# One transformer layer: two feed-forward blocks around a mixed-attention block

A Trainium2 kernel in Tile, and a series of changes to it. Each change is traced through the code, then its result is given.

The layer runs on tiles of 128 partitions by 1024 tokens, and in most matmuls each float32 operand is split into a float32r high part and a remainder so that three matmul products sum in PSUM. The feed-forward blocks and `mixer_out` use `seven`, which replaces eight block products by seven, with VectorE and GpSimd forming the sums of blocks. `mixer_in` makes projections, index scores and the relative-position bias, `latent` attends for eight heads in four pairs, and `project` stores sixteen gate tiles in DRAM that `mixer_out` later loads. DMAs on the sync queue move weights and intermediates; waits come from the tracked accesses of each tile, and slots of a tag are reused after a tile's last reader. `_InOrder` adds ordering-only edges, and `weave` traces `latent` whole before tying the gate matmuls to marks taken from it.

## The inputs

The reference program's inputs, by name, type and shape:

~~~text
x: float32 [1, 1024, 1024]
p: float32 [1, 1, 1024, 256]
ffn1_norm: float32 [1, 1024]
ffn1_w_in: float32 [1, 1024, 5632]
ffn1_w_out: float32 [1, 2816, 1024]
mix_norm: float32 [1, 1024]
mix_w_in: float32 [1, 1024, 6872]
gla_alpha_w: float32 [1, 16, 512]
gla_alpha_b: float32 [1, 512]
gla_out_norm: float32 [1, 1024]
gla_w_out: float32 [1, 1024, 1024]
ckv_norm: float32 [1, 128]
dsa_w_out: float32 [1, 1024, 1024]
rel_bias: float32 [32, 8]
mix_w_out: float32 [1, 1024, 1024]
ffn2_norm: float32 [1, 1024]
ffn2_w_in: float32 [1, 1024, 5632]
ffn2_w_out: float32 [1, 2816, 1024]
ple_norm: float32 [1, 1024]
ple_w_gate: float32 [1, 1024, 1024]
ple_w_proj: float32 [1, 256, 1024]
final_norm: float32 [1024]
~~~

## The kernel

This version passes the check below. Parts that the changes do not touch are left out, as marked.

~~~python
import math
from contextlib import ExitStack
import numpy as np
import concourse.bass as bass
import concourse.tile as tile
from concourse import mybir
F32 = mybir.dt.float32
FR = mybir.dt.float32r
U8 = mybir.dt.uint8
I32 = mybir.dt.int32
AF = mybir.ActivationFunctionType
ALU = mybir.AluOpType
AX = mybir.AxisListType
NOSYNC = mybir.DependencyInfo(mybir.DependencyClass.NoSync, mybir.DependencyReason.DATA)
PSUM = bass.MemoryType.PSUM
DRAM = bass.MemoryType.DRAM
P = 128
T = 1024
KD = 8
NF = 22
KP = KD // 2
FP = NF // 2
ROLE = (0, 2, 1, 3)
SETS = [(ROLE[r], list(range(r))) for r in (1, 2, 3)]
SETS += [(ROLE[k % 4], list(range(k, k + 4))) for k in range(FP - 4)]
SETS += [(ROLE[k % 4], list(range(k, FP))) for k in (FP - 3, FP - 1, FP - 2, FP - 4)]
EARLY = 3
TURN = [(i + 3) % FP for i in range(FP)]
PLAIN = 3
EPS = 1e-6
TOPK_PACE = 8.4
EARLY_FILL = 8
LEAD = 3
AFTER = 3
H = 4
LEVELS = (1, 2, 4, 8, 16, 32, 64)
AH = 8
SCALE = 128.0 ** -0.5
LOW31 = 2 ** 31 - 1
TINY = 2.0 ** -126
SIGNED = 6
TOPK_ROUND = 5.0
FUTURE = -2.0e38
NEG = -1.0e30
SEVEN = (1, 6, 7, 5, 4, 2, 3)
BLOCK = {1: 0, 2: 1, 4: 2, 5: 3, 6: 4, 7: 5, 3: 6}
G1, GM, G2, GP, GF, GO = (8 * i for i in range(6))
GAB, GCK, NG = 48, 52, 53
MISC, IQ, DKV, GQ, GK, GV, DQ, GR, GT = 0, 1, 5, 6, 10, 14, 22, 30, 38
def F(ap):
    return ap.bitcast(F32)
class Layer:
    def __init__(self, tc, a):
        self.tc, self.nc, self.a = tc, tc.nc, a
        self.pe, self.anchors = None, []
        self.te, self.ve, self.ac, self.pl = (_InOrder(tc, getattr(tc.nc, e)) for e in ("tensor", "vector", "scalar", "gpsimd"))
    def pool(self, name, bufs=1, side=None, space=None):
        kw = {}
        if space is not None:
            kw["space"] = space
        if space is not DRAM:
            kw["reuse_waits"] = "tile"
        if side is not None:
            kw["side"] = side
        cm = self.tc.tile_pool(name=name, bufs=bufs, **kw)
        return cm
    def unit(self, pool, tag, name, dtype=F32, bufs=None, shape=(P, T)):
        kw = {} if bufs is None else {"bufs": bufs}
        return pool.tile(list(shape), dtype, tag=tag, name=name, **kw)
    def banks(self, **tags):
        if self.pe is not None:
            self.pe.close()
        self.pe = ExitStack()
        self.pp = self.pe.enter_context(self.pool("ps" + "".join(tags), space=PSUM))
        self.tags = tags
        self.turn = {"d": 0, "s": 0}
    def psum(self, shape, dtype, tag=None, name=None):
        if tag in self.tags:
            return self.pp.tile(shape, dtype, tag=tag, name=name, bufs=self.tags[tag])
        more = {"d": "e", "s": "t"}[tag]
        own = {"d": 2, "s": 1}[tag]
        n = own + self.tags.get(more, 0)
        i = self.turn[tag]
        self.turn[tag] = (i + 1) % n
        if i < own:
            return self.pg.tile(shape, dtype, tag=tag, name=name, bufs=own)
        return self.pp.tile(shape, dtype, tag=more, name=name, bufs=self.tags[more])
    def weight(self, src, kt, small=None, ac=None, eng=None):
        nc = self.nc
        def tile_(tag, dtype):
            if small is not None:
                return small.tile([P, kt * P], dtype, tag="m", name=tag)
            return self.wp.tile([P, kt * P], dtype, tag=tag, name=tag, bufs=2)
# ... lines 94 to 96 left out
        wl = tile_("wl", FR)
        (ac or nc.scalar).activation(wh, raw, AF.Copy)
        (eng or self.weng).tensor_tensor(wl, raw, F(wh), op=ALU.subtract)
        return wh, wl
    def dense(self, src, kt, xs, w=None, halves=(0, 1), te=None, mid=None):
        te = te or self.nc.tensor
        wh, wl = w or self.weight(src, kt)
        ps = {h: self.psum([P, 512], F32, tag="d", name="pd") for h in halves}
        for k in range(kt):
            xh, xl = xs[k]
            ks = slice(k * P, (k + 1) * P)
            if te is self.te and self.anchors:
                te.last = self.anchors.pop(0) or te.last
            for w, moving in ((wh, (xh, xl)), (wl, (xh,))):
                for h in halves:
                    hs = slice(h * 512, h * 512 + 512)
                    for x in moving:
                        te.matmul(ps[h], w[:, ks], x[:, hs],
                                         start=(k == 0 and w is wh and x is xh),
                                         stop=(k == kt - 1 and w is wl))
            if mid is not None and k == kt - 3:
                next(mid, None)
        return [(slice(h * 512, h * 512 + 512), ps[h]) for h in halves]
    def split(self, src, pool, tag, gain=None, ac=None, eng=None):
        ac, eng = ac or self.nc.scalar, eng or self.nc.vector
        xh = pool.tile([P, T], FR, tag=tag, name="xh")
        xl = pool.tile([P, T], FR, tag=tag, name="xl")
        if gain is None:
            ac.activation(xh, src, AF.Copy)
            eng.tensor_tensor(xl, src, F(xh), op=ALU.subtract)
        else:
            g = self.gains[:, gain:gain + 1]
            ac.activation(xh, src, AF.Copy, scale=g)
            eng.scalar_tensor_tensor(xl, src, g, F(xh), op0=ALU.mult, op1=ALU.subtract)
        return xh, xl
    def rfactor(self, ss, n, out, direct=True, c0=0, c1=8):
        for _ in self.rsteps(ss, n, out, self.nc.tensor, direct, c0, c1):
            pass
    def rsteps(self, ss, n, out, te, direct=True, c0=0, c1=8):
        nc = self.nc
        nb = c1 - c0
        r = self.rp.tile([P, 8], F32, tag="r8", name="r8", bufs=2)[:, :nb]
# ... lines 139 to 158 left out
        rt = self.rp.tile([P, P], F32, tag="rt", name="rt", bufs=1)
        nc.vector.tensor_copy(rt[:nb, :], pt[:nb, :P])
        row = self.dr.tile([nb, P], F32, name="d_r")
# ... lines 162 to 164 left out
    def sums7(self, src, plain):
        nc = self.nc
        raw = self.wp.tile([P, 8, P], F32, tag="wr", name="wr", bufs=2)
        nc.sync.dma_start(raw[:, :4, :].rearrange("p a b -> p (a b)"), src)
        if not plain:
            a21, a11, a12, a22, s1, s2, s3, s4 = (raw[:, i, :] for i in range(8))
            add, sub = ALU.add, ALU.subtract
            for o, x, y, op in ((s1, a21, a22, add), (s2, s1, a11, sub), (s3, a11, a21, sub), (s4, a12, s2, sub)):
                self.pl.tensor_tensor(o, x, y, op=op)
        return raw, slice(0, 4) if plain else slice(1, 8)
    def split7(self, raw, use):
        nc = self.nc
        n = use.stop - use.start
        wh = self.wp.tile([P, n, P], FR, tag="wh", name="wh", bufs=2)
        wl = self.wp.tile([P, n, P], FR, tag="wl", name="wl", bufs=2)
        self.ac.activation(wh, raw[:, use, :], AF.Copy)
        self.ve.tensor_tensor(wl, raw[:, use, :], F(wh), op=ALU.subtract)
        return wh, wl
    def seven(self, w, xs, ps, first, last):
        wh, wl = w
        for p in SEVEN:
            i, x = BLOCK[p], xs[p]
            for ww, half in ((wh, 0), (wh, 1), (wl, 0)):
                self.te.matmul(ps[p], ww[:, i, :], x[:, half * 512:half * 512 + 512],
                                      start=first and ww is wh and half == 0, stop=last and ww is wl)
    def begin(self, steps):
        raws = [self.sums7(*steps[i]) for i in range(2)]
        ready = [self.split7(*r) for r in raws]
        return [self.sums7(*steps[2])], ready
    def part(self, src, pool, tag, eng, ac=None):
        o = pool.tile([P, T], FR, tag=tag, name="xo")
        (ac or self.ac).activation(o[:, :512], src, AF.Copy)
        eng.tensor_tensor(o[:, 512:], src, F(o[:, :512]), op=ALU.subtract)
        return o
    def diffs(self, pool, b1, b2, *eng):
        lo, hi = slice(0, 512), slice(512, 1024)
        t1, t2, t3, t4 = (pool.tile([P, 512], F32, tag="m", name="m") for _ in range(4))
        for e, o, x, y in zip(eng, (t1, t3, t2, t4), (b1[:, hi], b2[:, hi], b2[:, hi], b2[:, lo]),
                              (b1[:, lo], b1[:, hi], t1, t2)):
            e.tensor_tensor(o, x, y, op=ALU.subtract)
        return t1, t2, t3, t4
    def load(self, pool, src, *tiles):
        b = []
        for j in tiles:
            t = pool.tile([P, T], F32, tag="t", name="b")
            self.nc.sync.dma_start(t, src[j])
            b.append(t)
        return b
    def combine(self, ps, pool):
        m1, u2, u3 = (pool.tile([P, 512], F32, tag="m", name="m") for _ in range(3))
        self.ac.activation(m1, ps[1], AF.Copy)
        self.ve.tensor_tensor(u2, m1, ps[6], op=ALU.add)
        self.ve.tensor_tensor(u3, u2, ps[7], op=ALU.add)
        return m1, u2, u3
    def outputs(self, ps, pool, g, u):
        lo, hi = slice(0, 512), slice(512, 1024)
        m1, u2, u3 = self.combine(ps, pool)
        for o, x, p in ((u[:, hi], u3, 5), (g[:, hi], u2, 5), (u[:, lo], u3, 4), (g[:, lo], m1, 2),
                        (g[:, hi], g[:, hi], 3)):
            self.ve.tensor_tensor(o, x, ps[p], op=ALU.add)
    def ffn(self, hs, xs, R, w_in, w_out, gain, gain2, d, pool, xa, follow):
# ... lines 226 to 234 left out
        def ahead():
            ready.append(self.split7(*raws.pop(0)))
            if steps[self.at:]:
                raws.append(self.sums7(*steps[self.at]))
                self.at += 1
        def m():
            return pool.tile([P, 512], F32, tag="m", name="m")
        def sums(b1, b2, eng):
            return self.diffs(pool, b1, b2, self.ve, self.pl, eng, self.pl)
        def load(src, *tiles):
            return self.load(pool, src, *tiles)
        def early(kp):
            b = []
            for j in (2 * kp, 2 * kp + 1):
                t = pool.tile([P, T], F32, tag="t", name="xs")
                self.ve.scalar_tensor_tensor(t, hs[j], self.gains[:, gain + j:gain + j + 1], R,
                                               op0=ALU.mult, op1=ALU.mult)
                nc.sync.dma_start(d["xn"][j], t)
                b.append(t)
            t1, t2, t3, t4 = sums(*b, self.pl)
            nc.sync.dma_start(d["t4"][kp], t4)
            yield
            xin[kp] = {p: self.part(t, pool, "xb", self.ve) for p, t in ((6, t2), (7, t3), (5, t1))}
        def late(kp):
            b1, b2 = load(d["xn"], 2 * kp, 2 * kp + 1)
            t4 = m()
            nc.sync.dma_start(t4, d["t4"][kp])
            for p, t in ((1, b1[:, lo]), (4, t4), (2, b2[:, lo]), (3, b2[:, hi])):
                xin[kp][p] = self.part(t, xa, "x", self.pl if p > 3 else self.ve)
        def parts(i, *todo):
            for p, t in todo:
                ops.setdefault(i, {})[p] = self.part(t, *((xa, "x") if p < 5 else (pool, "xb")), self.ve)
# ... lines 267 to 291 left out
        def banks(keys):
            return {p: self.psum([P, 512], F32, tag="d", name="pd") for p in keys}
        for f in range(NF):
            for kp in range(KP):
# ... lines 296 to 317 left out
                if kp == KP - 1:
                    g = pool.tile([P, T], F32, tag="t", name="g")
                    u = pool.tile([P, T], F32, tag="t", name="u")
# ... lines 321 to 377 left out
    def norm(self, hs, xs_pool, gain, tpool, ordered):
# ... lines 379 to 382 left out
        R = self.unit(self.rp, "R", "R", bufs=1)
        def take(j):
            xs.append(self.split(hs[j], xs_pool, "x", gain + j, ac, ve))
            ss = parts[j % 2]
            if j < 2:
                ac.activation(ss, hs[j], AF.Square)
            else:
                sq = self.unit(tpool, "t", "sq")
                ac.activation(sq, hs[j], AF.Square)
                (ve if j % 2 or j > 3 else pl).tensor_tensor(ss, ss, sq, op=ALU.add)
            if j == KD - 1:
                ve.tensor_tensor(parts[0], parts[0], parts[1], op=ALU.add)
        return xs, take, R, self.rsteps(parts[0], T, R, self.te)
    def run(self):
# ... lines 397 to 404 left out
        for nm, n in (("h", 8), ("q", 4), ("k", 4), ("v", 8), ("sgr", 8), ("dq", 8), ("gate", 16),
                      ("og", 8), ("od", 8), ("hid", NF), ("xn", KD)):
            d[nm] = [dr.tile([P, T], F32, name=f"d_{nm}{i}") for i in range(n)]
        d["t4"] = [dr.tile([P, 512], F32, name=f"d_t4{i}") for i in range(KP)]
        d["ts"] = [dr.tile([P, T], F32, name=f"d_ts{i}") for i in range(2 * EARLY)]
        d["dkv"] = dr.tile([P, T], F32, name="d_dkv")
        d["bias"] = dr.tile([P, AH, 256], F32, name="d_bias")
        d["rel"] = dr.tile([AH, 384], F32, name="d_rel")
# ... lines 413 to 419 left out
        self.gains = cp.tile([P, NG], F32, name="gains")
# ... lines 421 to 427 left out
        self.ident = cp.tile([P, P], F32, name="ident")
        nc.sync.dma_start(self.ident, a["consts"][:, 0:128])
        self.ones = cp.tile([P, P], F32, name="ones")
        nc.vector.memset(self.ones, 1.0)
        self.mhalf = cp.tile([P, 8], F32, name="mhalf")
        nc.vector.memset(self.mhalf, -0.5)
        xs, take, R, rs = self.norm(hs, xp, G1, fp, False)
        for j in range(KD):
            take(j)
        xs, R, rs = self.ffn(hs, xs, (R, rs), a["w1i"], a["w1o"], G1, GM, d, fp, xp, (a["wm"][MISC], a["wm"][IQ]))
        for j in range(KD):
            nc.sync.dma_start(d["h"][j], hs[j])
        ef.close()
        self.banks(e=2, t=3)
        ek = ExitStack()
        mk = ek.enter_context(self.pool("mk"))
        em = ExitStack()
        mv = em.enter_context(self.pool("mv", side="right"))
        self.mixer_in(xs, (R, rs), d, mk, mv)
        self.banks(qk=3, pv=1, t=1)
        ea = ExitStack()
        at = ea.enter_context(self.pool("at"))
        gates = [(GT + i, d["gate"][i], AF.Sigmoid) for i in range(16)]
        self.weave(self.latent(d, at), self.project(gates[:16 - AFTER], xs, R, mv, te=self.te), 16 - AFTER)
        ea.close()
        ek.close()
        ey = ExitStack()
        yp = ey.enter_context(self.pool("y", bufs=16))
        hp = ey.enter_context(self.pool("h2"))
        og, first = self.linear_parts(d, yp, hp)
        self.te.last = self.marks[-1]
        for _ in self.project(gates[16 - AFTER:], xs, R, mv, te=self.te):
            pass
        em.close()
        ex.close()
        self.banks(e=5)
        self.weng = nc.vector
        ef = ExitStack()
        fp = _Tagged(ef.enter_context(self.pool("f2")), {"xb": 12, "t": 4, "m": 7})
        hs, xs, R, rs = self.mixer_out(d, og, first, yp, hp, fp)
        xs, R, rs = self.ffn(hs, xs, (R, rs), a["w2i"], a["w2o"], G2, GP, d, fp, yp, (a["wpg"][0], a["wpg"][1]))
        pxs = []
        for j in range(2):
            pj = self.unit(fp, "t", "pj")
            nc.sync.dma_start(pj, a["pT"][j])
            pxs.append(self.split(pj, fp, "xb"))
        ss = self.unit(fp, "xb", "ss")
        Rf = self.unit(fp, "xb", "Rf")
        for half in range(2):
            cs = slice(half * 512, half * 512 + 512)
            def pair(n, **kw):
                (_, pg), = self.dense(a["wpg"][n], KD, xs, halves=(half,), **kw)
                (_, pp), = self.dense(None, 2, pxs, w=self.weight(a["wpp"][n], 2, fp), halves=(half,))
                return pp, pg
# ... lines 482 to 486 left out
            for n in range(KD):
# ... lines 488 to 497 left out
                else:
                    nc.scalar.activation(g, h, AF.Square)
                    nc.vector.tensor_tensor(ss[:, cs], ss[:, cs], g, op=ALU.add)
            self.rfactor(ss, T, Rf, c0=4 * half, c1=4 * half + 4)
            for n in range(KD):
                h = hs[n][:, cs]
                nc.vector.scalar_tensor_tensor(h, h, self.gains[:, GF + n:GF + n + 1], Rf[:, cs],
                                               op0=ALU.mult, op1=ALU.mult)
                nc.sync.dma_start(a["out"][n][:, cs], h)
        ef.close()
        ey.close()
        ew.close()
        self.pe.close()
        es.close()
    def weave(self, first, second, n):
        self.marks = []
        for _ in first:
            pass
        end, m = len(self.marks), (n - LEAD) * KD
        spread = [None if i < 0 else self.marks[i] for i in (int(i * end / m) - EARLY_FILL for i in range(m))]
        self.anchors = [None] * (LEAD * KD) + spread
        for _ in second:
            pass
    def mixer_in(self, xs, R, d, mk, mv):
        nc, a = self.nc, self.a
        wm = a["wm"]
        R, rs = R
        cm = mk.tile([P, P], F32, name="cm")
        nc.sync.dma_start(cm, a["consts"][:, 256:384])
        self.m1 = mk.tile([P, 256], F32, name="m1")
        nc.sync.dma_start(self.m1, a["consts"][:, 384:640])
        eg = ExitStack()
        mi = eg.enter_context(self.pool("mi"))
        ei = ExitStack()
        mx = ei.enter_context(self.pool("mx"))
        def proj(i, **kw):
            return self.dense(wm[i], KD, xs, **kw)
        first = [proj(MISC, te=self.te, w=self.first.pop(0))]
        next(rs)
        first.append(proj(IQ, te=self.te, w=self.first.pop(0), mid=rs))
        self.weng = nc.gpsimd
        self.misc = misc = mi.tile([P, T], F32, name="misc")
        for hs, pm in first[0]:
            nc.vector.tensor_tensor(misc[:, hs], pm, R[:, hs], op=ALU.mult)
        zero = mv.tile([P, T], F32, tag="ev", name="zero", bufs=2)
        nc.vector.memset(zero, 0.0)
        kst = mx.tile([P, T], FR, name="kst")
        kz0 = mx.tile([P, T], FR, name="kz0")
        kz1 = mx.tile([P, T], FR, name="kz1")
        klo = mx.tile([P, T], FR, tag="rl", name="klo", bufs=2)
# ... lines 548 to 555 left out
        iw = mx.tile([P, 8, 8], F32, name="iw")
        sc = [None, None] + [mk.tile([P, (b + 1) * P], F32, name=f"sc{b}") for b in range(2, 8)]
        self.sc = sc
        def index_query(n):
            q = mv.tile([P, T], F32, tag="ev", name="iq", bufs=2)
            for hs, pq in proj(IQ + n) if n else first[1]:
                nc.vector.tensor_tensor(q[:, hs], pq, R[:, hs], op=ALU.mult)
            qh = [mx.tile([P, T], FR, tag="qh", name="qh", bufs=4) for _ in range(2)]
            ql = mx.tile([P, T], FR, tag="ql", name="ql", bufs=2)
            nc.scalar.activation(qh[0][lo], q[lo], AF.Copy)
            nc.scalar.activation(qh[1][hi], q[hi], AF.Copy)
            nc.vector.tensor_tensor(ql[lo], q[lo], F(qh[0][lo]), op=ALU.subtract)
            nc.vector.tensor_tensor(ql[hi], q[hi], F(qh[1][hi]), op=ALU.subtract)
            nc.sync.dma_start(F(qh[0][hi]), F(qh[0][lo]))
            nc.sync.dma_start(F(qh[1][lo]), F(qh[1][hi]))
            return qh, ql
        def index_score(n, qh, ql):
            for b in range(2, 8):
                nk = (b + 1) * P
                bs = slice(b * P, (b + 1) * P)
                for i in range(2):
                    h = 2 * n + i
                    cols = [(c, min(c + 512, nk)) for c in range(0, nk, 512)]
                    if b == 4:
                        cols = [(0, 384), (384, 640)]
                    pss = [self.psum([P, 512], F32, tag="s", name="psc") for _ in cols]
                    for (c0, c1), ps in zip(cols, pss):
                        nc.tensor.matmul(ps[:, :c1 - c0], qh[i][:, bs], kst[:, c0:c1], start=True, stop=False)
                    for (c0, c1), ps in zip(cols, pss):
                        nc.tensor.matmul(ps[:, :c1 - c0], ql[:, bs], (kz0, kz1)[i][:, c0:c1], start=False, stop=True)
                    r = mx.tile([P, T], F32, tag="rl", name="relu", bufs=2)
                    for (c0, c1), ps in zip(cols, pss):
                        nc.scalar.activation(r[:, c0:c1], ps[:, :c1 - c0], AF.Relu)
                    w = iw[:, b, h:h + 1]
                    if h == 0:
                        nc.vector.tensor_scalar(sc[b], r[:, :nk], w, None, op0=ALU.mult)
                    else:
                        nc.vector.scalar_tensor_tensor(sc[b], r[:, :nk], w, sc[b], op0=ALU.mult, op1=ALU.add)
        self.near_bias(d, mx)
        iq = [index_query(0)]
        for g in range(2):
            pt = self.psum([P, 4, P], F32, tag="s", name="ptr")
            for c in range(4):
                b = g * 4 + c
                nc.tensor.transpose(pt[:, c, :], misc[:, b * P:(b + 1) * P], self.ident)
            nc.vector.tensor_scalar(iw[:, g * 4:g * 4 + 4, :], pt[:, :, 96:104], 8.0 ** -0.5, 64.0 ** -0.5,
                                    op0=ALU.mult, op1=ALU.mult)
        for n in range(1, 4):
            iq.append(index_query(n))
            index_score(n - 1, *iq[n - 1])
        dkv = mv.tile([P, T], F32, tag="ev", name="dkv", bufs=2)
# ... lines 607 to 610 left out
        ei.close()
        rounds = self.topk(sc, cm, mv)
        todo = []
        for h in range(H):
# ... lines 615 to 633 left out
    def topk(self, sc, cm, mv):
# ... lines 635 to 637 left out
        def small(name, dtype=F32):
            return mv.tile([P, 6], dtype, name=f"k_{name}")
# ... lines 640 to 642 left out
        junk = [mv.tile([P, T], U8, name=f"k_junk{i}") for i in range(2)]
# ... lines 644 to 664 left out
        def update(bit, signed):
            c = slice(SIGNED - 2, 6) if signed else slice(0, SIGNED - 2)
            ve.tensor_tensor(t[:, c], s[:, c], thr[:, c], op=ALU.is_ge)
            ve.tensor_scalar(inc[:, c], t[:, c], -2.0 ** 31 if bit == 31 else 2.0 ** bit, None, op0=ALU.mult)
            ve.tensor_tensor(key[:, c], key[:, c], inc[:, c], op=ALU.bitwise_or)
            if bit == 31:
                ve.tensor_scalar(flip[:, c], key[:, c], 31, None, op0=ALU.arith_shift_right)
                ve.tensor_scalar(flip[:, c], flip[:, c], LOW31, None, op0=ALU.bitwise_xor)
                ve.tensor_scalar(flip[:, c], flip[:, c], LOW31 if signed else -2 ** 31, None,
                                 op0=ALU.bitwise_and if signed else ALU.bitwise_or)
# ... lines 675 to 710 left out
        for b in bl:
            n, c = (b + 1) * P, slice(b - 2, b - 1)
            le = junk[:, :n]
            eq, cum = (mv.tile([P, T], F32, tag="ev", name=nm, bufs=2)[:, :n] for nm in ("eq", "cum"))
# ... lines 715 to 722 left out
    def project(self, todo, xs, R, mv, te=None):
        nc = self.nc
        for w, dst, kind in todo:
            z = mv.tile([P, T], F32, tag="ev", name="z", bufs=2)
            for hs, pz in self.dense(self.a["wm"][w], KD, xs, te=te):
                nc.scalar.activation(z[:, hs], pz, AF.Copy, scale=SCALE if kind == "q" else 1.0)
            nc.gpsimd.tensor_tensor(z, z, R, op=ALU.mult)
            if kind is not None and kind != "q":
                nc.scalar.activation(z, z, kind)
            nc.sync.dma_start(dst, z)
            yield 10.4
    def gla(self, d, gp):
        nc, a = self.nc, self.a
        c8 = "p (c t) -> p c t"
        lm = gp.tile([P, len(LEVELS), 64], U8, name="lm")
        lf = gp.tile([P, len(LEVELS) * 64], F32, tag="A", name="lf", bufs=1)
        nc.sync.dma_start(lf, a["consts"][:, 1024:])
        nc.vector.tensor_copy(lm, lf.rearrange("p (l t) -> p l t", t=64))
        aw = gp.tile([P, H * P], F32, name="aw")
        nc.sync.dma_start(aw, a["alpha_w"])
        BUFS = {"e": 3, "X": 2, "o": 2}
        def u(tag, shape=(P, T), dtype=F32):
            return gp.tile(list(shape), dtype, tag=tag, name=f"g_{tag}", bufs=BUFS.get(tag, 1))
        def quarters(n=P):
            for g in range(2):
                yield slice(g * 4, g * 4 + 4), self.psum([P, 4, n], F32, tag="s", name="pq"), range(4 * g, 4 * g + 4)
        for h in range(H):
# ... lines 750 to 767 left out
            V = u("V", shape=(P, 8, 256))
# ... lines 769 to 776 left out
            A = u("A", shape=(P, 8, P))
# ... lines 778 to 783 left out
            for li, m in enumerate(LEVELS):
                nn = T // (2 * m)
                v3 = lambda t: t.rearrange("p (n j) -> p n j", j=2 * m)
                E, X = u("e"), u("X")
# ... lines 788 to 806 left out
            dec = gp.tile([P, 8], F32, tag="dec", name="dec", bufs=2)
# ... lines 808 to 822 left out
            S = u("S", shape=(P, 8, 256))
# ... lines 824 to 834 left out
            for half in range(2):
                es = slice(half * P, (half + 1) * P)
                o = u("o", shape=(P, 8, P))
                for gs, po, cc in quarters():
                    for i, c in enumerate(cc):
                        cs = slice(c * P, (c + 1) * P)
                        nc.tensor.matmul(po[:, i, :], V[:, c, es], A[:, c, :], start=True, stop=(c == 0))
                        if c:
                            nc.tensor.matmul(po[:, i, :], S[:, c, es], q[:, cs], start=False, stop=True)
                    nc.scalar.activation(o[:, gs, :], po, AF.Copy)
                o = o.rearrange("p c t -> p (c t)")
                nc.scalar.activation(sq[half], o, AF.Square)
                if half:
                    nc.gpsimd.tensor_tensor(sq[0], sq[0], sq[1], op=ALU.add)
                os.append(o)
                yield 3.4
            Ro = u("X")
            self.rfactor(sq[0], 2 * P, Ro, direct=False)
            for half in range(2):
# ... lines 854 to 856 left out
                nc.sync.dma_start(sg, d["sgr"][j])
                nc.vector.scalar_tensor_tensor(o, o, self.gains[:, GO + j:GO + j + 1], Ro,
                                               op0=ALU.mult, op1=ALU.mult)
                nc.gpsimd.tensor_tensor(o, o, sg, op=ALU.mult)
                nc.sync.dma_start(d["og"][j], o)
            yield 0
    def near_bias(self, d, pool):
        nc, a = self.nc, self.a
        def u(shape=(P, T)):
            return pool.tile(list(shape), F32, tag="bias", name="bias", bufs=3)
        rel = u()
        J, rel, oh = rel[:, :P], rel[:, P:2 * P], rel[:, 2 * P:2 * P + 384]
        nc.sync.dma_start(J, a["consts"][:, 128:256])
        nc.sync.dma_start(rel, a["rel"])
        nc.sync.dma_start(oh, a["consts"][:, 640:1024])
        pr = self.psum([P, 512], F32, tag="s", name="pr")
        nc.tensor.matmul(pr[:, :384], rel, oh, start=True, stop=True)
        rv = u()
        nc.vector.tensor_copy(rv[:, :384], pr[:, :384])
        nc.sync.dma_start(d["rel"], rv[:AH, :384])
        dd = d["rel"][:, :]
        for g in range(2):
            x = u((P, 4, 256))
            nc.sync.dma_start(x, bass.AP(dd.tensor, dd.offset + g * 4 * 384, [[1, P], [384, 4], [1, 256]]))
            for h in range(4):
                pr = self.psum([P, 512], F32, tag="s", name="pr")
                nc.tensor.matmul(pr[:, :256], J, x[:, h, :], start=True, stop=True)
                nc.scalar.activation(x[:, h, :], pr[:, :256], AF.Copy)
            nc.sync.dma_start(d["bias"][:, g * 4:g * 4 + 4, :], x)
    def latent(self, d, at):
        nc, a = self.nc, self.a
        BUFS = {"l": 5, "pt": 4, "q": 4, "ct": 2}
        def u(tag, shape=(P, T), dtype=F32):
            return at.tile(list(shape), dtype, tag=tag, name=f"a_{tag}", bufs=BUFS.get(tag, 1))
        dkv = u("l")
        nc.sync.dma_start(dkv, d["dkv"])
        ss = u("l")
        nc.scalar.activation(ss, dkv, AF.Square)
        Rc = u("l")
        self.rfactor(ss, P, Rc)
        nc.vector.scalar_tensor_tensor(dkv, dkv, self.gains[:, GCK:GCK + 1], Rc, op0=ALU.mult, op1=ALU.mult)
        cth, ctl = self.split(dkv, _Tagged(at, BUFS), "ct")
        ckh = at.tile([P, 8, P], FR, name="ckh")
        ckl = at.tile([P, 8, P], FR, name="ckl")
        for g in range(2):
            pt = self.psum([P, 4, P], F32, tag="s", name="ptc")
            for c in range(4):
                cc = g * 4 + c
                nc.tensor.transpose(pt[:, c, :], dkv[:, cc * P:(cc + 1) * P], self.ident)
            gs = slice(g * 4, g * 4 + 4)
            nc.scalar.activation(ckh[:, gs, :], pt, AF.Copy)
            nc.vector.tensor_tensor(ckl[:, gs, :], pt, F(ckh[:, gs, :]), op=ALU.subtract)
        yield 0
        for pair in range(AH // 2):
            qs = []
            bias = at.tile([P, 2, 256], F32, tag="bias", name="bias", bufs=2)
            nc.sync.dma_start(bias, d["bias"][:, 2 * pair:2 * pair + 2, :])
            for i in range(2):
                dq = u("l")
                nc.sync.dma_start(dq, d["dq"][2 * pair + i])
                qs.append(self.split(dq, _Tagged(at, BUFS), "q", eng=nc.gpsimd))
            for b in range(8):
                nk = (b + 1) * P
                bs = slice(b * P, (b + 1) * P)
                far = max(nk - 256, 0)
                ls = []
                for i in range(2):
                    h = 2 * pair + i
                    qh, ql = qs[i]
                    cols = {4: [(0, 384), (384, 640)], 5: [(0, 512), (512, 768)], 6: [(0, 512), (512, 896)],
                            7: [(0, 512), (512, 1024)]}.get(b, [(0, nk)])
                    pss = [self.psum([P, 512], F32, tag="qk", name="pqk") for _ in cols]
                    for (c0, c1), ps in zip(cols, pss):
                        nc.tensor.matmul(ps[:, :c1 - c0], qh[:, bs], cth[:, c0:c1], start=True, stop=False)
                        nc.tensor.matmul(ps[:, :c1 - c0], qh[:, bs], ctl[:, c0:c1], start=False, stop=False)
                    for (c0, c1), ps in zip(cols, pss):
                        nc.tensor.matmul(ps[:, :c1 - c0], ql[:, bs], cth[:, c0:c1], start=False, stop=True)
                    nm = at.tile([P, 256], F32, tag="nm", name="nm", bufs=4)
# ... lines 935 to 938 left out
                    st = at.tile([P, 6], F32, tag="st", name="st", bufs=4)
# ... lines 940 to 960 left out
                    ls.append(l)
                pv = self.psum([P, 512], F32, tag="pv", name="pv")
                for s0 in range(0, b + 1, 4):
                    s1 = min(s0 + 4, b + 1)
                    ph = u("pt", shape=(P, 4, 256), dtype=FR)
                    pl = u("pt", shape=(P, 4, 256), dtype=FR)
                    for s in range(s0, s1, 2):
                        e = min(s + 2, s1) - s
                        pt = self.psum([P, 2, 2, P], F32, tag="s", name="ptp")
                        for x in range(e):
                            for i in range(2):
                                nc.tensor.transpose(pt[:, x, i, :], ls[i][:, (s + x) * P:(s + x + 1) * P], self.ident)
                        src = pt[:, :e].rearrange("p a b c -> p a (b c)")
                        xs = slice(s - s0, s - s0 + e)
                        nc.scalar.activation(ph[:, xs, :], src, AF.Copy)
                        nc.vector.tensor_tensor(pl[:, xs, :], src, F(ph[:, xs, :]), op=ALU.subtract)
                    for s in range(s0, s1):
                        x = s - s0
                        nc.tensor.matmul(pv[:, :256], ckh[:, s, :], ph[:, x, :], start=(s == 0), stop=False)
                        nc.tensor.matmul(pv[:, :256], ckh[:, s, :], pl[:, x, :], start=False, stop=False)
                        ins = nc.tensor.matmul(pv[:, :256], ckl[:, s, :], ph[:, x, :], start=False, stop=(s == b))
                        self.marks.append(ins.ins.name)
                o = at.tile([P, 256], F32, tag="o", name="o", bufs=2)
                nc.scalar.activation(o, pv[:, :256], AF.Copy)
                for i in range(2):
                    nc.sync.dma_start(d["od"][2 * pair + i][:, bs], o[:, i * P:(i + 1) * P])
                yield
    def linear_parts(self, d, yp, hp):
        og = [hp.tile([P, T], F32, tag=f"h{j}", name="og") for j in range(KD)]
        for j in range(KD):
            self.nc.sync.dma_start(og[j], d["og"][j])
        lo, hi = slice(0, 512), slice(512, 1024)
        first = [{0: self.part(og[2 * kp][:, hi], yp, "x", self.ve)} for kp in range(KP)]
        for kp in range(KP):
            b1, b2 = og[2 * kp:2 * kp + 2]
            for p, t in ((1, b1[:, lo]), (2, b2[:, lo]), (3, b2[:, hi])):
                first[kp][p] = self.part(t, yp, "x", self.ve)
        return og, first
    def mixer_out(self, d, og, xin, yp, hp, fp):
        nc, a = self.nc, self.a
        lo, hi = slice(0, 512), slice(512, 1024)
        steps = [(a["wx"][n, kp], n == 0) for n in range(3 * KP) for kp in range(KP)]
        steps += [(a["w2i"][0, kp], True) for kp in range(3)]
        raws, ready = self.begin(steps)
        at = 3
        ys, hs, loads = [], [], {}
        def feed(kp, b):
            t1, t2, t3, t4 = self.diffs(fp, *b, self.ve, self.pl, self.ve, self.pl)
            new = [(1, b[0][:, lo]), (6, t2), (7, t3), (5, t1), (4, t4), (2, b[1][:, lo]), (3, b[1][:, hi])]
            return {p: self.part(t, *((yp, "x") if p < 5 else (fp, "xb")), self.ve) for p, t in new}
        for s in range(3 * KP * KP):
            q, n, kp = s // (KP * KP), s // KP % KP, s % KP
            if kp == 0:
                if s == KP:
                    self.turn["d"] = 0
                ps = {p: self.psum([P, 512], F32, tag="d", name="pd")
                      for p in ([(x, h) for x in range(2) for h in range(2)] if s == 0 else SEVEN)}
                if q < 2:
                    gates = []
                    for x in range(2):
                        g = self.unit(self.rp, ("ss", "R")[x], "gate", bufs=1)
                        nc.sync.dma_start(g, d["gate"][8 * q + 2 * n + x])
                        gates.append(g)
                if n == 0 and q:
                    xin = nxt
                if n == KP - 1:
                    nxt = []
            w = ready.pop(0)
            if s < KP:
                for i in range(2):
                    for x in range(2):
                        blk = ((1, 2), (0, 3))[x][i]
                        for h in range(2):
                            o = xin[kp][(1, 0, 2, 3)[2 * i + h]]
                            for ww, c in ((w[0], lo), (w[0], hi), (w[1], lo)):
                                self.te.matmul(ps[x, h], ww[:, blk, :], o[:, c],
                                               start=(kp == 0 and i == 0 and ww is w[0] and c == lo),
                                               stop=(kp == KP - 1 and i == 1 and ww is w[1]))
            else:
                self.seven(w, xin[kp], ps, kp == 0, kp == KP - 1)
            if kp == KP - 1:
                if q == 0:
                    out = [hp.tile([P, T], F32, tag=f"h{2 * n + x}", name="y") for x in range(2)]
                    ys += out
                elif q == 1:
                    out = [fp.tile([P, T], F32, tag="t", name="z") for x in range(2)]
# ... lines 1047 to 1050 left out
                else:
                    m1, u2, u3 = self.combine(ps, fp)
                    h1, h2 = hs[2 * n:2 * n + 2]
                    for t, p in ((h2[:, hi], 5), (h1[:, hi], 5), (h2[:, lo], 4), (h1[:, lo], 2), (h1[:, hi], 3)):
                        self.ve.tensor_tensor(t, t, ps[p], op=ALU.add)
            ready.append(self.split7(*raws.pop(0)))
            if at < len(steps):
                raws.append(self.sums7(*steps[at]))
                at += 1
            if s < KP:
                b = og[2 * kp:2 * kp + 2]
                t1, t2, t3, t4 = self.diffs(fp, *b, self.ve, self.pl, self.ve, self.pl)
                xin[kp].update({p: self.part(t, *((yp, "x") if p < 5 else (fp, "xb")), self.ve)
                                for p, t in ((6, t2), (7, t3), (5, t1), (4, t4))})
            if q == 0 and n == KP - 1:
                loads[kp] = self.load(fp, d["od"], 2 * kp, 2 * kp + 1)
            j = kp - 1 if n == KP - 1 else KP - 1 if n == 0 and kp == 0 and q else -1
            if j >= 0 and (q < 2 or j == KP - 1):
                i = q + (n > 0)
                fed = feed(j, loads.pop(j) if i == 1 else ys[2 * j:2 * j + 2])
                (nxt if n else xin).append(fed)
            if kp == KP - 1:
                if s < KP:
                    for x in range(2):
                        for h, c in enumerate((lo, hi)):
                            self.ve.tensor_tensor(out[x][:, c], ps[x, h], gates[x][:, c], op=ALU.mult)
                elif q == 0:
                    for o, g in zip(out, gates):
                        self.ve.tensor_tensor(o, o, g, op=ALU.mult)
                elif q == 1:
                    for x, (o, g) in enumerate(zip(out, gates)):
                        y = ys[2 * n + x]
                        self.ve.tensor_tensor(o, o, g, op=ALU.mult)
# ... lines 1084 to 1088 left out
            if q == 2 and n == 0 and kp == 1:
                for t in range(KD):
                    hs.append(hp.tile([P, T], F32, tag=f"h{t}", name="h"))
# ... lines 1092 to 1099 left out
class _InOrder:
    def __init__(self, tc, eng):
        self.tc, self.eng, self.last = tc, eng, None
    def __getattr__(self, name):
        def call(*args, **kw):
            ins = getattr(self.eng, name)(*args, **kw)
            if self.last is not None:
                self.tc.add_manual_dep(ins.ins, self.last, NOSYNC, reason="program order")
            self.last = ins.ins.name
            return ins
        return call
class _Tagged:
    def __init__(self, pool, bufs):
        self.p, self.b = pool, bufs
    def tile(self, shape, dtype, tag=None, name=None, bufs=None):
        return self.p.tile(shape, dtype, tag=tag, name=name, bufs=bufs or self.b.get(tag, 1))
def _bucket(dist):
    d = np.maximum(dist, 0)
    ratio = np.maximum(d, 1).astype(np.float32) / np.float32(16)
    large = 16 + (np.log(ratio) / np.float32(math.log(8.0)) * np.float32(16)).astype(np.int32)
    return np.where(d < 16, d, np.minimum(large, 31))
# ... lines 1121 to 1136 left out
def _tiles(w, n):
    kt = w.shape[0] // P
    return np.ascontiguousarray(w.reshape(kt, P, n, P).transpose(2, 1, 0, 3).reshape(n, P, kt * P))
def _blocks(w, kp, n, pairs):
    w = w.reshape(kp, 2, P, 2, n, P) if pairs == "far" else w.reshape(kp, 2, P, n, 2, P).transpose(0, 1, 2, 4, 3, 5)
    w = w.transpose(4, 0, 2, 3, 1, 5)
    w = np.stack([w[:, :, :, 1, 0], w[:, :, :, 0, 0], w[:, :, :, 0, 1], w[:, :, :, 1, 1]], axis=3)
    return np.ascontiguousarray(w).reshape(n, kp, P, 4 * P)
def _cols(v):
    return v.reshape(-1, P).T
# ... lines 1147 to 1175 left out
def kernel(**inputs):
# ... lines 1177 to 1180 left out
    aps = {n: nc.dram_tensor(n, v.shape, mybir.dt.from_np(v.dtype), kind="ExternalInput").ap()
           for n, v in arrays.items()}
    aps["out"] = nc.dram_tensor("out", (KD, P, T), F32, kind="ExternalOutput").ap()
# ... lines 1184 to 1189 left out
~~~

## The check

Each version is built for the chip and then run in the instruction-level simulator with its race detector on. The run must end, and the outputs must be finite and agree with the reference within bounds. A version can fail by a data race (a PSUM bank conflict among them), a semaphore race, a deadlock, NaN or inf, wrong values, a read of memory that it has not written, or a refusal by the build. The simulator fills memory that was never written with NaN and refuses most reads of bytes that still belong to an earlier tile. Tile gives a tile its slot at its first write; tiles of one tag take their slots in the order in which the code first writes them, while other ready work may be reordered; a deadlock over slots is found when the kernel is built.

## Change 1, to the kernel above

~~~diff
--- before.py
+++ after.py
@@ -29,8 +29,7 @@
 PLAIN = 3
 EPS = 1e-6
 TOPK_PACE = 8.4
-EARLY_FILL = 8
-LEAD = 3
+FILL_EARLY = 0
 AFTER = 3
 H = 4
 LEVELS = (1, 2, 4, 8, 16, 32, 64)
@@ -52,7 +51,7 @@
 class Layer:
     def __init__(self, tc, a):
         self.tc, self.nc, self.a = tc, tc.nc, a
-        self.pe, self.anchors = None, []
+        self.pe = None
         self.te, self.ve, self.ac, self.pl = (_InOrder(tc, getattr(tc.nc, e)) for e in ("tensor", "vector", "scalar", "gpsimd"))
     def pool(self, name, bufs=1, side=None, space=None):
         kw = {}
@@ -105,8 +104,6 @@
         for k in range(kt):
             xh, xl = xs[k]
             ks = slice(k * P, (k + 1) * P)
-            if te is self.te and self.anchors:
-                te.last = self.anchors.pop(0) or te.last
             for w, moving in ((wh, (xh, xl)), (wl, (xh,))):
                 for h in halves:
                     hs = slice(h * 512, h * 512 + 512)
@@ -448,14 +445,15 @@
         ea = ExitStack()
         at = ea.enter_context(self.pool("at"))
         gates = [(GT + i, d["gate"][i], AF.Sigmoid) for i in range(16)]
-        self.weave(self.latent(d, at), self.project(gates[:16 - AFTER], xs, R, mv, te=self.te), 16 - AFTER)
+        self.weave(self.latent(d, mk, at), self.project(gates[:16 - AFTER], xs, R, mv, te=self.te),
+                   16 - AFTER, 36 * AH // 2, FILL_EARLY)
         ea.close()
         ek.close()
         ey = ExitStack()
         yp = ey.enter_context(self.pool("y", bufs=16))
         hp = ey.enter_context(self.pool("h2"))
         og, first = self.linear_parts(d, yp, hp)
-        self.te.last = self.marks[-1]
+        self.te.last = self.mark
         for _ in self.project(gates[16 - AFTER:], xs, R, mv, te=self.te):
             pass
         em.close()
@@ -509,15 +507,15 @@
         ew.close()
         self.pe.close()
         es.close()
-    def weave(self, first, second, n):
-        self.marks = []
-        for _ in first:
-            pass
-        end, m = len(self.marks), (n - LEAD) * KD
-        spread = [None if i < 0 else self.marks[i] for i in (int(i * end / m) - EARLY_FILL for i in range(m))]
-        self.anchors = [None] * (LEAD * KD) + spread
-        for _ in second:
-            pass
+    def weave(self, first, second, n, price, early):
+        done, marks, self.mark = 0.0, [], None
+        for got in first:
+            done += got
+            while len(marks) < n and done >= price * len(marks) / n - early:
+                marks.append(self.mark)
+        for mark in marks:
+            self.te.last = mark
+            next(second)
     def mixer_in(self, xs, R, d, mk, mv):
         nc, a = self.nc, self.a
         wm = a["wm"]
@@ -591,7 +589,6 @@
                         nc.vector.tensor_scalar(sc[b], r[:, :nk], w, None, op0=ALU.mult)
                     else:
                         nc.vector.scalar_tensor_tensor(sc[b], r[:, :nk], w, sc[b], op0=ALU.mult, op1=ALU.add)
-        self.near_bias(d, mx)
         iq = [index_query(0)]
         for g in range(2):
             pt = self.psum([P, 4, P], F32, tag="s", name="ptr")
@@ -860,34 +857,35 @@
                 nc.gpsimd.tensor_tensor(o, o, sg, op=ALU.mult)
                 nc.sync.dma_start(d["og"][j], o)
             yield 0
-    def near_bias(self, d, pool):
-        nc, a = self.nc, self.a
-        def u(shape=(P, T)):
-            return pool.tile(list(shape), F32, tag="bias", name="bias", bufs=3)
-        rel = u()
-        J, rel, oh = rel[:, :P], rel[:, P:2 * P], rel[:, 2 * P:2 * P + 384]
-        nc.sync.dma_start(J, a["consts"][:, 128:256])
-        nc.sync.dma_start(rel, a["rel"])
-        nc.sync.dma_start(oh, a["consts"][:, 640:1024])
-        pr = self.psum([P, 512], F32, tag="s", name="pr")
-        nc.tensor.matmul(pr[:, :384], rel, oh, start=True, stop=True)
-        rv = u()
-        nc.vector.tensor_copy(rv[:, :384], pr[:, :384])
-        nc.sync.dma_start(d["rel"], rv[:AH, :384])
-        dd = d["rel"][:, :]
-        for g in range(2):
-            x = u((P, 4, 256))
-            nc.sync.dma_start(x, bass.AP(dd.tensor, dd.offset + g * 4 * 384, [[1, P], [384, 4], [1, 256]]))
-            for h in range(4):
-                pr = self.psum([P, 512], F32, tag="s", name="pr")
-                nc.tensor.matmul(pr[:, :256], J, x[:, h, :], start=True, stop=True)
-                nc.scalar.activation(x[:, h, :], pr[:, :256], AF.Copy)
-            nc.sync.dma_start(d["bias"][:, g * 4:g * 4 + 4, :], x)
-    def latent(self, d, at):
+    def latent(self, d, mk, at):
         nc, a = self.nc, self.a
         BUFS = {"l": 5, "pt": 4, "q": 4, "ct": 2}
         def u(tag, shape=(P, T), dtype=F32):
             return at.tile(list(shape), dtype, tag=tag, name=f"a_{tag}", bufs=BUFS.get(tag, 1))
+        rel = u("l")
+        nc.sync.dma_start(rel[:, :P], a["rel"])
+        oh = u("l")
+        nc.sync.dma_start(oh[:, :384], a["consts"][:, 640:1024])
+        J = u("l")[:, :P]
+        nc.sync.dma_start(J, a["consts"][:, 128:256])
+        pr = self.psum([P, 512], F32, tag="s", name="pr")
+        nc.tensor.matmul(pr[:, :384], rel[:, :P], oh[:, :384], start=True, stop=True)
+        rv = u("l")
+        nc.vector.tensor_copy(rv[:, :384], pr[:, :384])
+        nc.sync.dma_start(d["rel"], rv[:AH, :384])
+        X = u("pt", shape=(P, 4, 256))
+        X2 = u("pt", shape=(P, 4, 256))
+        dd = d["rel"][:, :]
+        for g, x in enumerate((X, X2)):
+            nc.sync.dma_start(x, bass.AP(dd.tensor, dd.offset + g * 4 * 384, [[1, P], [384, 4], [1, 256]]))
+        bs = [u("l", shape=(P, 4, 256)) for _ in range(2)]
+        for h in range(AH):
+            pr = self.psum([P, 512], F32, tag="s", name="pr")
+            nc.tensor.matmul(pr[:, :256], J, (X, X2)[h // 4][:, h % 4, :], start=True, stop=True)
+            nc.scalar.activation(bs[h // 4][:, h % 4, :], pr[:, :256], AF.Copy)
+        for g in range(2):
+            nc.sync.dma_start(d["bias"][:, g * 4:g * 4 + 4, :], bs[g])
+        yield 0
         dkv = u("l")
         nc.sync.dma_start(dkv, d["dkv"])
         ss = u("l")
@@ -979,12 +977,12 @@
                         nc.tensor.matmul(pv[:, :256], ckh[:, s, :], ph[:, x, :], start=(s == 0), stop=False)
                         nc.tensor.matmul(pv[:, :256], ckh[:, s, :], pl[:, x, :], start=False, stop=False)
                         ins = nc.tensor.matmul(pv[:, :256], ckl[:, s, :], ph[:, x, :], start=False, stop=(s == b))
-                        self.marks.append(ins.ins.name)
                 o = at.tile([P, 256], F32, tag="o", name="o", bufs=2)
                 nc.scalar.activation(o, pv[:, :256], AF.Copy)
                 for i in range(2):
                     nc.sync.dma_start(d["od"][2 * pair + i][:, bs], o[:, i * P:(i + 1) * P])
-                yield
+                self.mark = ins.ins.name
+                yield b + 1
     def linear_parts(self, d, yp, hp):
         og = [hp.tile([P, T], F32, tag=f"h{j}", name="og") for j in range(KD)]
         for j in range(KD):
~~~

The change replaces the per-`k` anchors in `dense` with one mark per projection in `weave`, and moves the bias computation from `near_bias` into the start of `latent`. Two things are to be checked: whether each tile of tags `"l"` and `"pt"` in `latent` gets its slot only after its predecessor's last reader, and whether the edges from `te.last = mark` form no cycle with slot waits.

Tag `"l"` has five slots, first written in the order `rel`, `oh`, `J`, `rv`, `bs[0]`, `bs[1]`, `dkv`, `ss`. `rel` and `oh` are last read by the single matmul into `pr[:, :384]`, which is traced before the sixth first write, the activation at `h` = 4. Those two slots can serve `bs[1]` and `dkv`. `rv` ends at its store to `d["rel"]` and `J` at the matmul of `h` = 7, both ahead of `ss`. Tag `"pt"` has four slots for `X`, `X2` and the first `ph` and `pl`; the fifth tile comes at `b` = 1, after every bias matmul. Each slot wait names readers earlier in the code.

The yields add up to 4 × 36 = 144, equal to `36 * AH // 2`, and the largest threshold is 144 × 12 / 13 = 132.9, so 13 marks drive 13 projections. The first mark is `None` and adds no edge. The others name `ckl` matmuls of `latent`, which is traced whole before `next(second)`. Edges and slot waits both point backwards in code order, so that order satisfies all of them and no cycle exists.

Verdict: it passes the check.

Result: the version passed the check.

## Change 2, to the kernel above

~~~diff
--- before.py
+++ after.py
@@ -105,8 +105,6 @@
         for k in range(kt):
             xh, xl = xs[k]
             ks = slice(k * P, (k + 1) * P)
-            if te is self.te and self.anchors:
-                te.last = self.anchors.pop(0) or te.last
             for w, moving in ((wh, (xh, xl)), (wl, (xh,))):
                 for h in halves:
                     hs = slice(h * 512, h * 512 + 512)
~~~

The change removes from `dense` the lines that pop `self.anchors` into `te.last`, so the matmuls of the `project` call in `weave` no longer take marks from `latent`. Two things are to be checked: whether every ordering between `project` and `latent` that correctness needs comes from tile dependencies, and whether the `"d"` PSUM tiles and `"ev"` tiles can always be released in the order in which they are first written.

The removed lines changed only which name `_InOrder` passes to `add_manual_dep`, and that edge is `NOSYNC`: it fixes an order when the program is scheduled and carries no wait. `project` reads `xs`, `R` and weights and stores `z` into `d["gate"]`; the printed part of `latent` loads `d["dkv"]`, `d["dq"]` and `d["bias"]` and stores `d["od"]`. Any hazard on these tiles, including the later load of `d["gate"]` in `mixer_out`, is ordered by their tracked accesses. `self.anchors` is still filled, but `dense` no longer reads it.

`self.banks(qk=3, pv=1, t=1)` has no tag `"e"`, so `"d"` rotates over its own two slots, one per half. `te.last` still chains the 48 matmuls of one projection before those of the next. A `"d"` slot is freed by the `AF.Copy` activation into `z`, which needs one of two `"ev"` slots, which needs the store of `z` two projections earlier. That store follows its own `gpsimd` multiply and sigmoid. Every link leads to the same projection or to earlier code, so the slots always come free in first-write order.

Verdict: it passes the check.

Result: the version passed the check.

## Change 3, to the kernel above

~~~diff
--- before.py
+++ after.py
@@ -888,6 +888,30 @@
         BUFS = {"l": 5, "pt": 4, "q": 4, "ct": 2}
         def u(tag, shape=(P, T), dtype=F32):
             return at.tile(list(shape), dtype, tag=tag, name=f"a_{tag}", bufs=BUFS.get(tag, 1))
+        rel = u("l")
+        nc.sync.dma_start(rel[:, :P], a["rel"])
+        oh = u("l")
+        nc.sync.dma_start(oh[:, :384], a["consts"][:, 640:1024])
+        J = u("l")[:, :P]
+        nc.sync.dma_start(J, a["consts"][:, 128:256])
+        pr = self.psum([P, 512], F32, tag="s", name="pr")
+        nc.tensor.matmul(pr[:, :384], rel[:, :P], oh[:, :384], start=True, stop=True)
+        rv = u("l")
+        nc.vector.tensor_copy(rv[:, :384], pr[:, :384])
+        nc.sync.dma_start(d["rel"], rv[:AH, :384])
+        X = u("pt", shape=(P, 4, 256))
+        X2 = u("pt", shape=(P, 4, 256))
+        dd = d["rel"][:, :]
+        for g, x in enumerate((X, X2)):
+            nc.sync.dma_start(x, bass.AP(dd.tensor, dd.offset + g * 4 * 384, [[1, P], [384, 4], [1, 256]]))
+        bs = [u("l", shape=(P, 4, 256)) for _ in range(2)]
+        for h in range(AH):
+            pr = self.psum([P, 512], F32, tag="s", name="pr")
+            nc.tensor.matmul(pr[:, :256], J, (X, X2)[h // 4][:, h % 4, :], start=True, stop=True)
+            nc.scalar.activation(bs[h // 4][:, h % 4, :], pr[:, :256], AF.Copy)
+        for g in range(2):
+            nc.sync.dma_start(d["bias"][:, g * 4:g * 4 + 4, :], bs[g])
+        yield 0
         dkv = u("l")
         nc.sync.dma_start(dkv, d["dkv"])
         ss = u("l")
~~~

The change adds a second computation of the bias at the start of `latent`, in tiles of tags `"l"` and `"pt"`, while the call to `near_bias` in `mixer_in` stays. Two things are to be checked: whether the second writes of `d["rel"]` and `d["bias"]` are ordered against the accesses made by `near_bias`, and whether the six new `"l"` tiles can share five slots without a circular wait.

`d["rel"]` and `d["bias"]` are tiles of the DRAM pool, so each access to them enters the tracked history. `near_bias` stores `d["rel"]` once, loads it twice through `bass.AP(dd.tensor, ...)` and stores `d["bias"]` twice. In `latent` the store from `rv[:AH, :384]` follows that store and both loads, the loads into `X` and `X2` follow the new store, and each half of `d["bias"]` is stored again after its first store. The DMA page of the Trainium skill says that a shared queue does not order two DMAs and that a full completion count does; the generated waits are such counts. Both passes start from the same `a["rel"]` and `a["consts"]` columns, so the loaded bias is the same.

Before `bs[1]` the five slots of `"l"` hold `rel`, `oh`, `J`, `rv` and `bs[0]`. `rel` and `oh` are released by the matmul into `pr[:, :384]`, which needs two loads and one of two `"s"` slots. `bs[1]` is first written at `h` = 4, from `J` and `X2`, and `X2` descends from `rv`. Nothing on that path waits for `bs[1]`, so no circle closes.

Verdict: it passes the check.

Result: the version passed the check.

## Change 4, on top of change 1

~~~diff
--- before.py
+++ after.py
@@ -29,7 +29,7 @@
 PLAIN = 3
 EPS = 1e-6
 TOPK_PACE = 8.4
-FILL_EARLY = 0
+LAT_SHARE = 0.99
 AFTER = 3
 H = 4
 LEVELS = (1, 2, 4, 8, 16, 32, 64)
@@ -445,8 +445,7 @@
         ea = ExitStack()
         at = ea.enter_context(self.pool("at"))
         gates = [(GT + i, d["gate"][i], AF.Sigmoid) for i in range(16)]
-        self.weave(self.latent(d, mk, at), self.project(gates[:16 - AFTER], xs, R, mv, te=self.te),
-                   16 - AFTER, 36 * AH // 2, FILL_EARLY)
+        self.weave(self.latent(d, mk, at), self.project(gates[:16 - AFTER], xs, R, mv), LAT_SHARE)
         ea.close()
         ek.close()
         ey = ExitStack()
@@ -507,15 +506,21 @@
         ew.close()
         self.pe.close()
         es.close()
-    def weave(self, first, second, n, price, early):
-        done, marks, self.mark = 0.0, [], None
-        for got in first:
-            done += got
-            while len(marks) < n and done >= price * len(marks) / n - early:
-                marks.append(self.mark)
-        for mark in marks:
-            self.te.last = mark
-            next(second)
+    def weave(self, first, second, share):
+        c1 = c2 = 0.0
+        while True:
+            if c2 * share <= c1 * (1 - share):
+                got = next(second, None)
+                if got is not None:
+                    c2 += got
+                    continue
+                c2 = math.inf
+            got = next(first, None)
+            if got is None:
+                break
+            c1 += got
+        for _ in second:
+            pass
     def mixer_in(self, xs, R, d, mk, mv):
         nc, a = self.nc, self.a
         wm = a["wm"]
@@ -885,7 +890,7 @@
             nc.scalar.activation(bs[h // 4][:, h % 4, :], pr[:, :256], AF.Copy)
         for g in range(2):
             nc.sync.dma_start(d["bias"][:, g * 4:g * 4 + 4, :], bs[g])
-        yield 0
+        yield 4.0
         dkv = u("l")
         nc.sync.dma_start(dkv, d["dkv"])
         ss = u("l")
@@ -982,7 +987,7 @@
                 for i in range(2):
                     nc.sync.dma_start(d["od"][2 * pair + i][:, bs], o[:, i * P:(i + 1) * P])
                 self.mark = ins.ins.name
-                yield b + 1
+                yield 0.9 * (b + 1)
     def linear_parts(self, d, yp, hp):
         og = [hp.tile([P, T], F32, tag=f"h{j}", name="og") for j in range(KD)]
         for j in range(KD):
@@ -1019,10 +1024,6 @@
                         g = self.unit(self.rp, ("ss", "R")[x], "gate", bufs=1)
                         nc.sync.dma_start(g, d["gate"][8 * q + 2 * n + x])
                         gates.append(g)
-                if n == 0 and q:
-                    xin = nxt
-                if n == KP - 1:
-                    nxt = []
             w = ready.pop(0)
             if s < KP:
                 for i in range(2):
@@ -1066,7 +1067,11 @@
             if j >= 0 and (q < 2 or j == KP - 1):
                 i = q + (n > 0)
                 fed = feed(j, loads.pop(j) if i == 1 else ys[2 * j:2 * j + 2])
-                (nxt if n else xin).append(fed)
+                if j < KP - 1:
+                    nxt = [] if j == 0 else nxt
+                    nxt.append(fed)
+                else:
+                    xin = nxt + [fed]
             if kp == KP - 1:
                 if s < KP:
                     for x in range(2):
~~~

The change makes `weave` alternate `latent` and `project` by cost share, issues `project` there without `self.te`, and moves the assignments of `nxt` and `xin` in `mixer_out` to after `feed`. Two things are to be checked: whether `xin[kp]` holds the current `q`'s operands whenever `self.seven` reads it, and whether the alternating code order lets every `"ev"` and `"d"` tile obtain its slot.

`ready` is consumed in the order of `steps`, so at `q` = 1, `n` = 0, `kp` = 0 the popped `w` comes from `a["wx"][4, 0]`. The operands for `q` = 1 are fed from `d["od"]`: `j` of 0, 1 and 2 at `n` = 3 go into `nxt`, and `j` = 3 comes at this very step. In the version it starts from, `xin = nxt` stood in the `kp == 0` block, ahead of the matmuls. Now the only switch is `xin = nxt + [fed]`, after `feed`, and `self.seven(w, xin[kp], ps, kp == 0, kp == KP - 1)` has already run. That call takes `xin[0]` of `q` = 0, built from `og`. The read is legal: 12 new and 4 old `"x"` tiles fill the 16 slots. At `q` = 2 the `d["od"]` operands likewise stand in for `ys[0:2]`.

In `weave`, one projection costs 10.4 × 0.99 = 10.296, while all of `latent` offers 133.6 × 0.01 = 1.336. One projection therefore precedes `latent` and twelve follow. Each `"d"` and `"ev"` tile has its readers before the next reuse. The slots hold, but the `n` = 0 sums contain a wrong product block.

Verdict: it gives wrong values.

Result: the version gave wrong values.

~~~text
output 0 (1, 1024, 1024): relative error 5.136e-01 (under 2e-2 is asked for); farthest at (0, 553, 228): 2.3122658729553223 for -0.9372878074645996
~~~

## Change 5, on top of change 2

~~~diff
--- before.py
+++ after.py
@@ -29,7 +29,6 @@
 PLAIN = 3
 EPS = 1e-6
 TOPK_PACE = 8.4
-EARLY_FILL = 8
 LEAD = 3
 AFTER = 3
 H = 4
@@ -52,7 +51,7 @@
 class Layer:
     def __init__(self, tc, a):
         self.tc, self.nc, self.a = tc, tc.nc, a
-        self.pe, self.anchors = None, []
+        self.pe = None
         self.te, self.ve, self.ac, self.pl = (_InOrder(tc, getattr(tc.nc, e)) for e in ("tensor", "vector", "scalar", "gpsimd"))
     def pool(self, name, bufs=1, side=None, space=None):
         kw = {}
@@ -446,14 +445,15 @@
         ea = ExitStack()
         at = ea.enter_context(self.pool("at"))
         gates = [(GT + i, d["gate"][i], AF.Sigmoid) for i in range(16)]
-        self.weave(self.latent(d, at), self.project(gates[:16 - AFTER], xs, R, mv, te=self.te), 16 - AFTER)
+        self.weave(self.latent(d, at), self.project(gates[:16 - AFTER], xs, R, mv, te=self.te),
+                   [max(0, i - LEAD + 0.5) * 36 * AH // 2 / (16 - AFTER - LEAD) for i in range(16 - AFTER)])
         ea.close()
         ek.close()
         ey = ExitStack()
         yp = ey.enter_context(self.pool("y", bufs=16))
         hp = ey.enter_context(self.pool("h2"))
         og, first = self.linear_parts(d, yp, hp)
-        self.te.last = self.marks[-1]
+        self.te.last = self.mark
         for _ in self.project(gates[16 - AFTER:], xs, R, mv, te=self.te):
             pass
         em.close()
@@ -507,15 +507,15 @@
         ew.close()
         self.pe.close()
         es.close()
-    def weave(self, first, second, n):
-        self.marks = []
-        for _ in first:
-            pass
-        end, m = len(self.marks), (n - LEAD) * KD
-        spread = [None if i < 0 else self.marks[i] for i in (int(i * end / m) - EARLY_FILL for i in range(m))]
-        self.anchors = [None] * (LEAD * KD) + spread
-        for _ in second:
-            pass
+    def weave(self, first, second, starts):
+        done, marks, self.mark = 0.0, [], None
+        for got in first:
+            while len(marks) < len(starts) and done >= starts[len(marks)]:
+                marks.append(self.mark)
+            done += got
+        for mark in marks:
+            self.te.last = mark or self.te.last
+            next(second)
     def mixer_in(self, xs, R, d, mk, mv):
         nc, a = self.nc, self.a
         wm = a["wm"]
@@ -977,12 +977,12 @@
                         nc.tensor.matmul(pv[:, :256], ckh[:, s, :], ph[:, x, :], start=(s == 0), stop=False)
                         nc.tensor.matmul(pv[:, :256], ckh[:, s, :], pl[:, x, :], start=False, stop=False)
                         ins = nc.tensor.matmul(pv[:, :256], ckl[:, s, :], ph[:, x, :], start=False, stop=(s == b))
-                        self.marks.append(ins.ins.name)
                 o = at.tile([P, 256], F32, tag="o", name="o", bufs=2)
                 nc.scalar.activation(o, pv[:, :256], AF.Copy)
                 for i in range(2):
                     nc.sync.dma_start(d["od"][2 * pair + i][:, bs], o[:, i * P:(i + 1) * P])
-                yield
+                self.mark = ins.ins.name
+                yield b + 1
     def linear_parts(self, d, yp, hp):
         og = [hp.tile([P, T], F32, tag=f"h{j}", name="og") for j in range(KD)]
         for j in range(KD):
~~~

The change has `weave` record one mark per projection from a list `starts`, compared with the cost that `latent` yields, then advance `second` once per mark. Two things are to be checked: whether `marks` reaches the length of `starts`, so that every gate in `gates[:16 - AFTER]` is projected and stored, and whether each `te.last = mark or self.te.last` names an instruction that can precede the matmuls that follow.

`starts` has 13 entries: three zeros, then 14.4 × (i − 2.5) for `i` from 3, ending at 9.5 × 36 × 8 // 2 / 10 = 136.8. `latent` yields 0 once and then `b + 1` for eight blocks in four pairs, 144 in all. `weave` runs its `while` before `done += got`, so the last test, at `got` = 8, sees `done` = 136. Since 136 is below 136.8, the thirteenth mark is not appended, and the loop ends without another test. `for mark in marks` therefore calls `next(second)` 12 times, and `project` stores gates 0 to 11. The later `project(gates[16 - AFTER:], ...)` begins at gate 13.

The first three marks are `None`, and `mark or self.te.last` keeps the running chain. The other nine name `ckl` matmuls in `latent`, all traced before the first `next(second)`, so each can precede what follows it. That place holds.

In `mixer_out`, `nc.sync.dma_start(g, d["gate"][8 * q + 2 * n + x])` at `q` = 1, `n` = 2, `x` = 0 loads index 12, a DRAM tile that no store has filled, and gets NaN.

Verdict: it produces NaN or inf.

Result: the version produced NaN or inf.

~~~text
NonfiniteError: d_gate12_115 has 131072 nan elements, 100%
~~~
